# A change to a kernel

A Trainium2 kernel in Tile. Each change is traced through the code before it is run; then its result is given, and at the end why.

## The inputs

From the reference program:

~~~python
D_MODEL = 2048
BATCH = 1
SEQ = 512
DEPTH = 1
DEC_BATCH = 8
DEC_SEQ = 4
PAST_LEN = 2048
PAGE_SIZE = 128
N_META = 16
WINDOW = 128
BLOCK = 128
A_HEADS = 16
A_KV_HEADS = 4
A_GROUP = A_HEADS // A_KV_HEADS
A_HEAD_DIM = 64
A_ROT_DIM = A_HEAD_DIM // 4
A_ROPE_THETA = 500000.0
A_WIDTH = A_HEADS * A_HEAD_DIM
A_KV_WIDTH = A_KV_HEADS * A_HEAD_DIM
R_HEADS = 8
R_KEY_DIM = 128
R_VAL_DIM = 256
R_QK_WIDTH = R_HEADS * R_KEY_DIM
R_V_WIDTH = R_HEADS * R_VAL_DIM
R_ROPE_THETA = 10000.0
R_CHUNK = 128
EPS = 1e-6
GN_EPS = 1e-5
NEG_INF = -1e30
SPLITS = (A_WIDTH, A_KV_WIDTH, A_KV_WIDTH, A_WIDTH, R_QK_WIDTH, R_QK_WIDTH, R_V_WIDTH, R_V_WIDTH, D_MODEL, D_MODEL)
SPLIT_POINTS = tuple(int(s) for s in np.cumsum(SPLITS)[:-1])
IN_WIDTH = sum(SPLITS)
kernel_name = "hybrid_swa_sink_retention_meta_step"
_first_inputs = setup_inputs
_narrow_inputs = setup_inputs
~~~

The reference program's inputs, by name, type and shape:

~~~text
x_prompt: float32 [1, 512, 2048]
x_sample: float32 [8, 4, 2048]
cache_win_k: float32 [1, 8, 128, 4, 64]
cache_win_v: float32 [1, 8, 128, 4, 64]
state_ret: float32 [1, 8, 8, 128, 256]
meta_tokens: float32 [16, 2048]
norm_gain: float32 [1, 2048]
w_in: float32 [1, 2048, 12800]
q_norm_gain: float32 [1, 64]
k_norm_gain: float32 [1, 64]
attn_sinks: float32 [1, 16]
ret_gn_gain: float32 [1, 2048]
ret_gn_bias: float32 [1, 2048]
w_branch_attn: float32 [1, 1024, 2048]
w_branch_ret: float32 [1, 2048, 2048]
w_out: float32 [1, 2048, 2048]
~~~

## The kernel

This version passes the check below. Parts that the changes do not touch are left out, as marked.

~~~python
from contextlib import ExitStack
import numpy as np
import concourse.bass as bass
import concourse.tile as tile
from concourse import mybir
from concourse._compat import with_exitstack
F32 = mybir.dt.float32
F32R = mybir.dt.float32r
AF = mybir.ActivationFunctionType
ALU = mybir.AluOpType
AX = mybir.AxisListType
P = 128
D = 2048
NK = 16
SEQ = 512
NS = 32
NM = 16
TF = 560
TC = 544
NEG = -1e30
RH = 8
LG = np.log(1.0 - np.exp(np.linspace(np.log(1.0 / 32), np.log(1.0 / 512), RH))).astype(np.float32)
C_QA, C_KA, C_VA, C_ZA = 0, 1024, 1280, 1536
C_QR, C_KR, C_VR, C_ZR, C_GA, C_GR = 2560, 3584, 4608, 6656, 8704, 10752
def rope_angles(pos, rot, theta):
    half = rot // 2
    arg = np.float32(-np.log(theta) * 2.0) * np.arange(half, dtype=np.float32) / np.float32(rot)
    inv = np.exp(arg.astype(np.float64))
    ang = pos.astype(np.float32)[:, None] * inv.astype(np.float32)[None, :]
    a = ang.astype(np.float64)
    return np.cos(a).astype(np.float32), np.sin(a).astype(np.float32)
def shape_tables():
    f = np.float32
    t = {}
    t["c_ident"] = np.eye(P, dtype=f)
    pos = np.concatenate([16 + np.arange(SEQ), 2048 + np.tile(np.arange(4), 8), np.arange(NM)])
    pad = np.zeros(5 * P, np.int64)
    pad[:TF] = pos
    c, s = rope_angles(pad, 16, 500000.0)
    cc = np.concatenate([c, c], 1).reshape(5, P, 16).transpose(1, 0, 2)
    ss = np.concatenate([-s, s], 1).reshape(5, P, 16).transpose(1, 0, 2)
    t["c_arope"] = np.ascontiguousarray(np.stack([cc, ss], 1)).reshape(P, 160)
    c, s = rope_angles(pos, 128, 10000.0)
    t["c_rcos"] = np.ascontiguousarray(np.concatenate([c, c], 1).T)
    t["c_rsin"] = np.ascontiguousarray(np.concatenate([s, -s], 1).T)
    q = np.arange(P)[:, None]
    j = np.arange(P)[None, :]
    t["c_mask"] = np.concatenate(
        [np.where(j > q, 0, NEG), np.zeros((P, NM)), np.where(j <= q, 0, NEG), np.zeros((P, NM))],
        1).astype(f)
    sm = np.full((8, P, 176), NEG, f)
    for b in range(8):
        for g in range(4):
            for r in range(32):
                row = 32 * g + r
                tt = r % 4
                if r >= 16:
                    sm[b, row] = 0
                    continue
                sm[b, row, :128] = np.where(np.arange(128) > tt, 0, NEG)
                sm[b, row, 128 + 4 * b:128 + 4 * b + tt + 1] = 0
                sm[b, row, 160:176] = 0
    t["c_smask"] = sm
    sel = np.zeros((16, P), f)
    for g in range(4):
        for r in range(16):
            sel[4 * g + r // 4, 32 * g + r] = 1
    t["c_sel"] = sel
    lg = LG.astype(np.float64)
    ks = 128.0 ** -0.5
    rel = np.arange(P)[None, :] - np.arange(P)[:, None]
    dec = np.where(rel[None] >= 0, np.exp(np.maximum(rel, 0)[None] * lg[:, None, None]), 0.0) * ks
    qd = np.exp((np.arange(P)[None, :] + 1.0) * lg[:, None])
    t["c_dec"] = dec.astype(f)
    t["c_qdec"] = qd.astype(f)
    sd = np.zeros((RH, P, P), np.float64)
    for b in range(8):
        for t1 in range(4):
            for t2 in range(t1 + 1):
                col = 32 * (b % 4) + 4 * (b // 4) + t1
                for r in range(3):
                    sd[:, 32 * r + 4 * b + t2, col] = np.exp((t1 - t2) * lg) * ks
    t["c_sdec"] = sd.astype(f)
    wk = np.zeros((P, 2, RH), np.float64)
    wk[:, 0] = np.exp((127.0 - np.arange(P))[:, None] * lg[None]) * ks
    wk[:96, 1] = np.exp((3.0 - np.arange(96) % 4)[:, None] * lg[None]) * ks
    wk[96:112, 1] = np.exp((15.0 - np.arange(16))[:, None] * lg[None]) * ks
    mb = ((np.arange(P)[:, None] % 32) // 4 == np.arange(8)[None, :]) & (np.arange(P) < 96)[:, None]
    t["c_small"] = np.concatenate([wk.reshape(P, 16), mb], 1).astype(f)
    return t
TABLES = shape_tables()
@with_exitstack
def hybrid_step(ctx: ExitStack, tc: tile.TileContext, A, O):
    nc = tc.nc
    NSLOT = 50
    NLATE = 27
    NRAW = 6
    NSPL = 6
    W_AHEAD = 3
    NACT = 4
    LAG = 2
    D2, D3, D4, DQ = 2, 4, 3, 5
    ctx.enter_context(tc.manual_schedule())
    const = ctx.enter_context(tc.tile_pool(name="const", bufs=1))
    slotp = ctx.enter_context(tc.tile_pool(name="slotp", bufs=NSLOT))
    spl = ctx.enter_context(tc.tile_pool(name="spl", bufs=NSPL))
    k4 = ctx.enter_context(tc.tile_pool(name="k4", bufs=NRAW))
    sm = ctx.enter_context(tc.tile_pool(name="sm", bufs=3))
    dram = ctx.enter_context(tc.tile_pool(name="dram", bufs=1, space=bass.MemoryType.DRAM))
    st_setup, st_att, st_ret = ExitStack(), ExitStack(), ExitStack()
    pmain = ctx.enter_context(tc.tile_pool(name="pmain", bufs=2, space=bass.MemoryType.PSUM))
    psetup = st_setup.enter_context(tc.tile_pool(name="psetup", bufs=4, space=bass.MemoryType.PSUM))
    att = st_att.enter_context(tc.tile_pool(name="att", bufs=1))
    pools = {}
    def slot(dt=F32, name="slot"):
        return slotp.tile([P, TF], dt, tag="slot", name=name)
    def t4(dt=F32, name="t4"):
        return k4.tile([P, 1024], dt, tag="k4", name=name)
    def psb(name="psb"):
        return pools["side"].tile([P, 512], F32, tag="ps", name=name)
    def psmain(name="pm"):
        return pmain.tile([P, 2, 512], F32, tag="pm", name=name)
    def cst(shape, name, src=None, dt=F32):
        t = const.tile(shape, dt, name=name)
        if src is not None:
            nc.sync.dma_start(t, src)
        return t
    def tr(out, in_, n=P):
        nc.tensor.transpose(out, in_, ident[:n, :n])
    def split(hi, lo, src, eng=nc.vector):
        nc.scalar.activation(out=hi, in_=src, func=AF.Copy)
        eng.tensor_tensor(out=lo, in0=src, in1=hi.bitcast(F32), op=ALU.subtract)
    def r3(ap, n):
        return ap.rearrange("p (a n) -> p a n", n=n)
    a_scr = dram.tile([8, P, TC], F32, name="a_scr")
    m_scr = dram.tile([NK, P, TC], F32, name="m_scr")
    g_scr = dram.tile([NK, P, TC], F32, name="g_scr")
    r_scr = dram.tile([NK, P, TC], F32, name="r_scr")
    s_scr = dram.tile([NK, P, TC], F32, name="s_scr")
    nhalf = cst([P, 16], "nhalf")
    nc.gpsimd.memset(nhalf, -0.5)
    ss = cst([P, 5, 4], "xss")
    nc.gpsimd.memset(ss, 0.0)
    xparts = [[] for _ in range(5)]
    xp = A["x_prompt"][0].rearrange("(i p) d -> i p d", p=P)
    def load_x(i, cs=range(4)):
        for c in cs:
            t = slot(name="xin")
            nc.sync.dma_start(t[:, :512], xp[i][:, c * 512:c * 512 + 512])
            xparts[i].append(t[:, :512])
    ident = const.tile([P, P], F32, name="ident")
    gains_r = const.tile([48, P], F32, name="gains_r")
    def load_ext():
        xparts[4] = []
        for c in range(2):
            t = t4(name="xext")
            cs = slice(c * 1024, c * 1024 + 1024)
            nc.sync.dma_start(t[0:NS], A["x_sample"].rearrange("b t d -> (b t) d")[:, cs])
            nc.sync.dma_start(t[NS:48], A["meta_tokens"][:, cs])
            xparts[4] += [t[:48, :512], t[:48, 512:1024]]
    def rsqrt(out, in_, scale, eps, n):
        p = in_.shape[0]
        nc.vector.tensor_scalar(out=out, in0=in_, scalar1=scale, scalar2=eps, op0=ALU.mult, op1=ALU.add)
        nc.gpsimd.tensor_tensor(out=out, in0=out, in1=nhalf[:p, :n], op=ALU.pow)
    gains = cst([P, 48], "gains")
    xrs = cst([P, 5], "xrs")
    def sq(i, c):
        n = P if i < 4 else 48
        junk = att.tile([P, 512], F32, name="xjunk", bufs=2)
        x = xparts[i][c]
        if c % 2 == 0:
            nc.scalar.activation(out=junk[:n, :512], in_=x, func=AF.Square, accum_out=ss[:n, i, c:c + 1])
        else:
            nc.vector.scalar_tensor_tensor(out=junk[:n, :512], in0=x, scalar=1.0, in1=x, op0=ALU.mult,
                                           op1=ALU.mult, accum_out=ss[:n, i, c:c + 1])
    def norm(i):
        n = P if i < 4 else 48
        r = xrs[:, i:i + 1]
        nc.vector.tensor_reduce(out=r, in_=ss[:, i], axis=AX.X, op=ALU.add)
        rsqrt(r, r, 1.0 / D, 1e-6, 1)
        for c in range(4):
            x = xparts[i][c]
            if c == 3:
                nc.scalar.activation(out=x, in_=x, func=AF.Copy, scale=r[:n])
            else:
                nc.vector.tensor_scalar(out=x, in0=x, scalar1=r[:n], scalar2=None, op0=ALU.mult)
    XH, XL = [], []
    def make_x(k, half):
        if half == 0:
            XH.append(slot(F32R, "xh"))
            XL.append(slot(F32R, "xl"))
        px = psetup.tile([P, 512], F32, tag="px", name="px")
        c0, c1 = (0, 256) if half == 0 else (256, TF)
        for i in ((0, 1) if half == 0 else (2, 3, 4)):
            n = P if i < 4 else 48
            o = i * P - c0
            tr(px[:, o:o + n], xparts[i][k // 4][:, (k % 4) * P:(k % 4) * P + P], n)
        h, l = XH[k][:, c0:c1], XL[k][:, c0:c1]
        g = gains[:, k:k + 1]
        nc.scalar.activation(out=h, in_=px[:, :c1 - c0], func=AF.Copy, scale=g)
        nc.vector.scalar_tensor_tensor(out=l, in0=px[:, :c1 - c0], scalar=g, in1=h.bitcast(F32),
                                       op0=ALU.mult, op1=ALU.subtract)
    def start(j0, j1):
        load_x(0)
        nc.sync.dma_start(ident, A["c_ident"])
        for i, nm in enumerate(("norm_gain", "ret_gn_gain", "ret_gn_bias")):
            nc.sync.dma_start(gains_r[16 * i:16 * i + 16], A[nm].rearrange("o (k p) -> (o k) p", p=P))
        load_x(1)
        run_load(j0, 0)
        run_load(j0, 1)
        run_load(j1, 0)
        load_x(2)
        load_ext()
        load_x(3)
        run_load(j1, 1)
        for t, src in late_loads:
            nc.sync.dma_start(t, src)
        pg = psetup.tile([P, 512], F32, tag="px", name="pg")
        tr(pg[:, :48], gains_r, 48)
        nc.vector.tensor_copy(gains, pg[:, :48])
        for i in range(2):
            for c in range(4):
                sq(i, c)
            norm(i)
        for j in (j0, j1):
            j.cuts = ((0, 256), (256, TF))
        for k in range(3):
            make_x(k, 0)
        run_split(j0, 0)
        plan = {2: "20 21", 4: "22 23", 6: "n2", 9: "40 41", 10: "42 43", 11: "n4", 14: "30 31", 15: "32 33"}
        for k in range(NK):
            if k + 3 < NK:
                make_x(k + 3, 0)
            if k >= LAG:
                run_mm(j0, k - LAG, (0,))
            for o in plan.get(k, "").split():
                if o[0] == "n":
                    norm(int(o[1]))
                else:
                    sq(int(o[0]), int(o[1]))
            if k in (1, 5, 8):
                run_split(j0, {1: 1, 5: 2, 8: 3}[k], nc.gpsimd)
            if k in (9, 11):
                run_split(j1, {9: 0, 11: 1}[k], nc.gpsimd)
        norm(3)
        for k in range(NK - LAG, NK):
            run_mm(j0, k, (0,))
        for k in range(3):
            make_x(k, 1)
        j1.ahead = 8
        for k in range(j1.ahead):
            run_mm(j1, k, (0,))
        for k in range(NK):
            run_mm(j0, k, (1,))
            if k + 3 < NK:
                make_x(k + 3, 1)
            if k in (8, 13):
                run_split(j1, {8: 2, 13: 3}[k], nc.gpsimd)
        st_setup.close()
        pools["side"] = ctx.enter_context(tc.tile_pool(name="pside", bufs=4, space=bass.MemoryType.PSUM))
        j0.evac(None)
    late_loads = []
    def lcst(shape, name, src, pool=const):
        t = pool.tile(shape, F32, name=name)
        late_loads.append((t, src))
        return t
    mask = lcst([P, 288], "mask", A["c_mask"], pool=att)
    arope = lcst([P, 2, 5, 1, 16], "arope", A["c_arope"].rearrange("p (s a o d) -> p s a o d", s=2, a=5, o=1), pool=att)
    small = lcst([P, 24], "small", A["c_small"])
    qkg = att.tile([P, 2, 1, 64], F32, name="qkg")
    late_loads.append((qkg[:, 0], A["q_norm_gain"].unsqueeze(0).to_broadcast([P, 1, 64])))
    late_loads.append((qkg[:, 1], A["k_norm_gain"].unsqueeze(0).to_broadcast([P, 1, 64])))
    sinkb = lcst([P, 16], "sinkb", A["attn_sinks"].to_broadcast([P, 16]))
    sinkr = att.tile([P, 1], F32, name="sinkr")
    sel = lcst([16, P], "sel", A["c_sel"], pool=att)
    sinkc = lcst([16, 1], "sinkc", A["attn_sinks"].rearrange("o h -> h o"), pool=att)
    class Job:
        def __init__(self, w, c0, nk, rhs, n, evac, pre=None, need=None, kdone=None):
            self.w, self.c0, self.nk, self.rhs, self.n, self.evac = w, c0, nk, rhs, n, evac
            self.pre, self.need, self.kdone, self.cuts, self.ahead = pre, need, kdone, None, 0
            self.banked, self.tile = False, None
            self.ps, self.raw = None, None
            self.nsteps = nk // 4
    class Pair:
        STEPS = ((1, 0, True), (6, 1, True), (5, 2, True), (7, 1, False), (2, 0, False), (4, 1, False), (3, 2, False))
        nsteps = 7
        bank = 0
        def __init__(self, w, c0, nk, rhs, n, evac, pre=None, need=None, func=AF.Copy):
            self.w, self.c0, self.nk, self.rhs, self.n, self.evac = w, c0, nk, rhs, n, evac
            self.pre, self.need, self.func = pre, need, func
            self.raw, self.wsp = {}, {}
            self.y, self.got = None, 0
    pair_banks = []
    borrowed = [3]
    def pair_load(job, q):
        f, k = ((0, 0), (1, 0), (1, 1), (0, 1))[q]
        kh = job.nk // 2
        t = t4(name="wraw")
        wv = job.w[k * kh * P:(k + 1) * kh * P, job.c0 + f * P:job.c0 + f * P + P].rearrange("(k p) c -> p k c", p=P)
        nc.sync.dma_start(r3(t[:, :kh * P], P), wv)
        job.raw[q] = t[:, :kh * P]
        job.got += 1
    def wsum(out, a, b):
        nc.vector.tensor_tensor(out=out, in0=a, in1=b, op=ALU.add)
    def pair_sum(job, s):
        n = job.nk // 2 * P
        r = job.raw
        if s == 0:
            r["x"] = t4(name="wsum")[:, :n]
            wsum(r["x"], r[0], r[1])
        elif s == 1:
            wsum(r[0], r["x"], r[2])
        elif s == 2:
            wsum(r[1], r[1], r[2])
        elif s == 3:
            wsum(r[0], r[0], r[3])
    def pair_split(job, s):
        n = job.nk // 2 * P
        r = job.raw
        if s == 0:
            pair_sum(job, 0)
        src = r[0] if s < 2 else r.pop({2: 1, 3: "x", 4: 3, 5: 2, 6: 0}[s])
        hi, lo = (spl.tile([P, 1024], F32R, tag="spl", name="wspl")[:, :n] for _ in range(2))
        split(hi, lo, src)
        job.wsp[s] = r3(hi, P), r3(lo, P)
        pair_sum(job, s + 1)
    def pair_step(job, s):
        if s == 0:
            if not pair_banks:
                pair_banks.extend(psb(f"pp{i}") for i in range(4))
            c = Pair.bank
            Pair.bank += 3
            job.ps = [pair_banks[(c + i) % 4][:, :job.n] for i in range(3)]
            job.y = job.pre()
        n = job.n
        form, bank, fresh = Pair.STEPS[s]
        wh, wl = job.wsp.pop(s)
        kh = job.nk // 2
        seq = [(wh, k, q) for k in range(kh) for q in range(2)] + [(wl, k, 0) for k in range(kh)]
        for i, (w, k, q) in enumerate(seq):
            nc.tensor.matmul(job.ps[bank], w[:, k], job.rhs(form, k)[q], start=fresh and i == 0,
                             stop=i == len(seq) - 1, skip_group_check=True)
            if i % 6 == 5:
                clock[0] += 1
                side_step()
        a, b, d = job.ps
        (y0a, y0b), (y1a, y1b) = ((y[:, :n], y[:, n:2 * n]) for y in job.y)
        if s == 0:
            nc.scalar.activation(out=y1a, in_=a, func=AF.Copy)
        elif s == 1:
            nc.vector.tensor_tensor(out=y0b, in0=b, in1=y1a, op=ALU.add)
        elif s == 3:
            nc.vector.tensor_tensor(out=y1b, in0=b, in1=y1a, op=ALU.add)
            nc.vector.scalar_tensor_tensor(out=y1b, in0=d, scalar=-1.0, in1=y1b, op0=ALU.mult, op1=ALU.subtract)
        elif s == 4:
            nc.scalar.activation(out=y0a, in_=a, func=job.func)
        elif s == 5:
            nc.vector.scalar_tensor_tensor(out=y1a, in0=b, scalar=-1.0, in1=y1a, op0=ALU.mult, op1=ALU.subtract)
        elif s == 6:
            nc.vector.tensor_tensor(out=y0b, in0=d, in1=y0b, op=ALU.add)
        job.evac(s)
    def run_load(job, hf):
        if isinstance(job, Pair):
            return pair_load(job, hf)
        if hf == 0:
            job.raw, job.wsp = job.raw or {}, {}
        raw = t4(name="wraw")
        wv = job.w[hf * 8 * P:(hf + 1) * 8 * P, job.c0:job.c0 + P].rearrange("(k p) c -> p k c", p=P)
        nc.sync.dma_start(r3(raw, P), wv)
        job.raw[hf] = raw
    def run_split(job, s, eng=nc.vector):
        if isinstance(job, Pair):
            return pair_split(job, s)
        if s == 0 and job.pre:
            job.pre()
        src = r3(job.raw[s // 2], P)[:, 4 * (s % 2):4 * (s % 2) + 4]
        wt = spl.tile([P, 2, 4, P], F32R, tag="spl", name="wspl")
        hi, lo = wt[:, 0], wt[:, 1]
        split(hi, lo, src, eng)
        job.wsp[s] = hi, lo
        if s % 2 == 1:
            job.raw.pop(s // 2)
    def run_mm(job, k, hs=(0, 1)):
        if k == 0 and not job.ps:
            if job.banked:
                job.ps = [pair_banks[(Pair.bank + h) % 4] for h in range(2)]
                Pair.bank += 2
            else:
                t = job.tile = psmain("pproj")
                job.ps = [t[:, h] for h in range(2)]
        ps = job.ps
        cuts = job.cuts or ((0, job.n), (job.n, 2 * job.n))
        wh, wl = (w[:, k % 4] for w in job.wsp[k // 4])
        xh, xl = job.rhs(k)
        st, en = k == 0, k == job.nk - 1
        for w, x, a, e in ((wh, xh, st, False), (wh, xl, False, False), (wl, xh, False, en)):
            for h in hs:
                c0, c1 = cuts[h]
                nc.tensor.matmul(ps[h][:, :c1 - c0], w, x[:, c0:c1], start=a, stop=e)
    waiting, active = [], []
    clock = [0]
    def side_add(gen, delay=2):
        waiting.append([gen, clock[0] + delay])
    def side_step(nact=NACT, force=False):
        while waiting and len(active) < nact:
            active.append(waiting.pop(0))
        best = None
        for e in list(active):
            if e[1] <= clock[0] or force:
                if best is None or e[1] < best[1]:
                    best = e
                if not force:
                    break
        if best is None:
            return bool(active)
        try:
            d = next(best[0])
            best[1] = clock[0] + (d or 2)
        except StopIteration:
            active.remove(best)
        return True
    def side_drain(cond=lambda: False):
        while not cond() and (active or waiting):
            side_step(force=True)
    def run_jobs(jobs):
        steps = [(j, s) for j in jobs for s in range(j.nsteps)]
        loads = [(j, h) for j in jobs for h in range(4 if isinstance(j, Pair) else j.nsteps // 2)]
        start(jobs[0], jobs[1])
        loaded, done_ = 4, 8
        def held(job, s):
            return 2 if isinstance(job, Pair) else 1
        def lacking(job, s):
            return isinstance(job, Pair) and job.got < (3 if s < 2 else 4)
        def load_more():
            nonlocal loaded
            while loaded < len(loads):
                job = loads[loaded][0]
                live = sum(len(j.raw) for j in seen if j.raw)
                if isinstance(job, Pair):
                    spare = any(isinstance(j, Pair) and j.raw and not j.begun for j in seen + [job])
                    if live + spare >= NRAW - borrowed[0]:
                        return
                elif live >= 3:
                    return
                if job not in seen:
                    job.begun = False
                    job.raw = {}
                    seen.append(job)
                run_load(*loads[loaded])
                loaded += 1
        seen = [jobs[0], jobs[1]]
        for i, (j, s) in enumerate(steps):
            if i < 4:
                continue
            while done_ <= min(i + W_AHEAD, len(steps) - 1):
                if sum(held(*steps[q]) for q in range(i, done_ + 1)) > NSPL:
                    break
                load_more()
                if lacking(*steps[done_]):
                    if done_ > i:
                        break
                    side_drain(lambda: done.get("late"))
                    load_more()
                run_split(*steps[done_])
                steps[done_][0].begun = True
                done_ += 1
                load_more()
            seen[:] = [q for q in seen if q.raw or not getattr(q, "begun", True)]
            if isinstance(j, Pair):
                if s == 0 and j.need:
                    side_drain(j.need)
                pair_step(j, s)
                continue
            if s == 0 and j.need:
                side_drain(j.need)
            for k in range(4 * s, 4 * s + 4):
                run_mm(j, k, (1,) if k < j.ahead else (0, 1))
                if j.kdone:
                    j.kdone(k)
                if k == j.nk - 1:
                    j.evac(j.ps if j.banked else j.tile[:, :, :j.n])
                clock[0] += 1
                side_step()
                if k % 2:
                    side_step()
    def xr(k):
        return XH[k], XL[k]
    def evac_copy(ps, dst, n):
        nc.scalar.activation(out=r3(dst[:, :2 * n], n), in_=ps, func=AF.Copy)
    KH, KL = [None] * 4, [None] * 4
    done = {}
    rt = {}
    kxT = att.tile([P, 2, 48], F32, name="kxT")
    V4 = att.tile([P, 1024], F32, name="v4a")
    V4v = r3(V4, 256)
    vx = att.tile([48, 256], F32, name="vx")
    vz = att.tile([P, 4, 2, 64], F32, name="vz")
    nc.gpsimd.memset(vz, 0.0)
    vms = att.tile([P, 4, P], F32R, name="vms")
    qz = att.tile([P, 1024], F32, name="qz")
    qzv = qz.rearrange("p (b g c) -> p b g c", b=8, g=4)
    nc.gpsimd.memset(qz, 0.0)
    szs = att.tile([P, 8, 32], F32, name="szs")
    def to_tokens(raw, next_):
        kt = att.tile([P, 5, P], F32, tag="kt", name="kt", bufs=2)
        pa, pb = psb("pta"), psb("ptb")
        for i in range(4):
            tr(pa[:, i * P:i * P + P], raw[:, i * P:i * P + P])
        w = next_
        tr(pb[:w, :P], raw[:, SEQ:SEQ + w])
        nc.gpsimd.memset(kt[:, 4], 1.0)
        nc.scalar.activation(out=kt[:, 0:4], in_=r3(pa, P), func=AF.Copy)
        nc.vector.tensor_copy(kt[:w, 4], pb[:w, :P])
        return kt
    def norm_rope(kt, which):
        kv = kt.rearrange("p a (h d) -> p (a h) d", d=64)
        k4d = kt.rearrange("p a (h d) -> p a h d", d=64)
        sq = att.tile([P, 10, 64], F32, tag="sq", name="sq", bufs=1)
        nc.scalar.activation(out=sq, in_=kv, func=AF.Square)
        rs = sm.tile([P, 10, 1], F32, name="rs")
        rs2 = rs.rearrange("p a o -> p (a o)")
        nc.vector.tensor_reduce(out=rs2, in_=sq, axis=AX.X, op=ALU.add)
        rsqrt(rs2, rs2, 1.0 / 64, 1e-6, 10)
        yield 6
        nc.vector.tensor_tensor(out=kv, in0=kv, in1=rs.to_broadcast([P, 10, 64]), op=ALU.mult)
        nc.vector.tensor_tensor(out=kv, in0=kv, in1=qkg[:, which].to_broadcast([P, 10, 64]), op=ALU.mult)
        t1 = att.tile([P, 5, 2, 16], F32, name="rt1")
        t2 = att.tile([P, 5, 2, 16], F32, name="rt2")
        cc = arope[:, 0].to_broadcast([P, 5, 2, 16])
        nc.vector.tensor_tensor(out=t1, in0=k4d[:, :, :, 0:16], in1=cc, op=ALU.mult)
        for a, b in ((0, 8), (8, 0)):
            s = arope[:, 1, :, :, a:a + 8].to_broadcast([P, 5, 2, 8])
            nc.vector.tensor_tensor(out=t2[:, :, :, a:a + 8], in0=k4d[:, :, :, b:b + 8], in1=s, op=ALU.mult)
        nc.vector.tensor_tensor(out=k4d[:, :, :, 0:16], in0=t1, in1=t2, op=ALU.add)
    def k_side(n, raw):
        kt = to_tokens(raw, 48)
        yield 3
        yield from norm_rope(kt, 1)
        yield 6
        pk, pe = [psb("pk"), psb("pk2")], psb("pke")
        for i in range(4):
            o = pk[i // 2]
            c = 144 * (i % 2)
            tr(o[:, c:c + P], kt[:, i])
            if i < 3:
                nc.tensor.transpose(o[:, c + P:c + 144], kt[NS:48, 4], ident[NS:48, NS:48])
        tr(pe[:, :48], kt[:48, 4], 48)
        nc.vector.tensor_copy(kxT[:, n], pe[:, :48])
        for j in range(2):
            kh, kl = (att.tile([P, TF], F32R, tag="kk", name=q, bufs=8) for q in ("kh", "kl"))
            src = slice(64 * j, 64 * j + 64)
            for d in (slice(0, 64), slice(64, 128)):
                for c, w in ((0, 288), (288, 272)):
                    nc.scalar.activation(out=kh[d, c:c + w], in_=pk[c // 288][src, :w], func=AF.Copy)
            for d in (slice(0, 64), slice(64, 128)):
                for c, w in ((0, 288), (288, 272)):
                    nc.vector.tensor_tensor(out=kl[d, c:c + w], in0=pk[c // 288][src, :w],
                                            in1=kh[d, c:c + w].bitcast(F32), op=ALU.subtract)
# ... lines 559 to 564 left out
    def v_side(n, raw):
        pa, pb = psb("pva"), psb("pvb")
        for i in range(4):
            tr(pa[:, i * P:i * P + P], raw[:, i * P:i * P + P])
        tr(pb[:48, :P], raw[:, SEQ:TF])
        yield
        cs = slice(n * P, n * P + P)
# ... lines 572 to 585 left out
    def pair_side(i, raw, get_sz):
# ... lines 587 to 595 left out
        Q = []
# ... lines 597 to 612 left out
    def block_side(i, blk, Q, st, get_sz):
        g = i // 2
        nkeys = 272 if blk else 144
        c0 = 144 * (blk - 1) if blk else 0
        m0 = 0 if blk else 144
        ko, mo = (144, P) if blk else (0, P)
        tt = slot(name="ptile")
        pt3 = r3(tt[:, :2 * nkeys], nkeys)
        mx = sm.tile([P, 2], F32, name="mx")
        sums = sm.tile([P, 2], F32, name="sums")
        for j in range(2):
            ps = psb("psc")
            lq = Q[j][:, blk * P:blk * P + P]
            nc.tensor.matmul(ps[:, :nkeys], lq, KH[g][:, c0:c0 + nkeys], start=True, stop=False)
            nc.tensor.matmul(ps[:, :nkeys], lq, KL[g][:, c0:c0 + nkeys], start=False, stop=True)
            nc.vector.tensor_tensor_reduce(out=pt3[:, j], in0=ps[:, :nkeys], in1=mask[:, m0:m0 + nkeys],
                                           scale=0.125, scalar=sinkb[:, 2 * i + j:2 * i + j + 1],
                                           op0=ALU.add, op1=ALU.max, accum_out=mx[:, j:j + 1])
        yield 2
        nmx = sm.tile([P, 2], F32, name="nmx")
        es = sm.tile([P, 2], F32, name="es")
# ... lines 634 to 645 left out
        pc = sm.tile([P, 4, 2, NM], F32, tag="s512", name="pc", bufs=9)
        nc.gpsimd.tensor_copy(pc, pt3[:, :, mo:mo + NM].unsqueeze(1).to_broadcast([P, 4, 2, NM]))
        yield D3
        pT = psb("pT")
# ... lines 650 to 653 left out
        PT = slot(name="PT")
        a0 = 0 if blk else P
        nc.scalar.activation(out=r3(PT[:, :512], 256)[:, :, a0:], in_=r3(pT, 256)[:, :, a0:], func=AF.Copy)
        yield D4
# ... lines 658 to 663 left out
        for src, rh in ((V4v[:, max(blk - 1, 0), gs], 0), (V4v[:, blk, gs], P)):
            if rh == 0 and blk == 0:
                continue
            for j in range(2):
                o = po[64 * j:64 * j + 64, blk * P:blk * P + P]
                nc.tensor.matmul(o, src, PT[:, j * 256 + rh:j * 256 + rh + P],
                                 start=("s", j) not in st, stop=False, skip_group_check=True)
                st["s", j] = True
        pM = psb("pM")
# ... lines 673 to 680 left out
        yield 4
        nc.tensor.matmul(po, vms[:, g], st["ms"][:, :512], start=False, stop=True, skip_group_check=True)
        sz = get_sz()
        nc.vector.tensor_tensor(out=sz[:, :512], in0=po, in1=sz[:, :512], op=ALU.mult)
        nc.gpsimd.tensor_copy(szs[:, i], sz[:, 512:TC])
        nc.sync.dma_start(a_scr[i][:, 0:512], sz[:, :512])
        done["o", i] = True
    def sample_load(b2):
        t, m = att.tile([P, 1024], F32, name="kvc", bufs=2), slot(name="smk")
        tv = t.rearrange("p (s b d) -> p s b d", s=2, b=2)
        for q, nm in enumerate(("k", "v")):
            nc.sync.dma_start(tv[:, q], A["cache_win_" + nm][0, 2 * b2:2 * b2 + 2].rearrange("b p h d -> p b (h d)"))
        mv = r3(m[:, :352], 176)
        nc.sync.dma_start(mv, A["c_smask"][2 * b2:2 * b2 + 2].rearrange("b p n -> p b n"))
        return tv[:, 0], tv[:, 1], mv
    smp = []
    def sample_work(bb, st):
        for b in range(bb, 8, 2):
# ... lines 699 to 711 left out
            mx = sm.tile([P, 1], F32, name="smx")
            sums = sm.tile([P, 1], F32, name="ssum")
            nmx = sm.tile([P, 1], F32, name="snmx")
            es = sm.tile([P, 1], F32, name="ses")
# ... lines 716 to 728 left out
            PT = slot(name="sPT")
# ... lines 730 to 735 left out
            for g in range(4):
                o = po[32 * g:32 * g + 32, 64 * b:64 * b + 64]
                nc.tensor.matmul(o, PT[:, 32 * g:32 * g + 32], vcv[:, bb, 64 * g:64 * g + 64], start=True, stop=False)
                nc.tensor.matmul(o, PT[:48, P + 32 * g:P + 32 * g + 32], vx[:, 64 * g:64 * g + 64],
                                 start=False, stop=True)
            st["n"] += 1
            if st["n"] in (2, 4):
                smp.append(sample_load(len(smp)))
    def sample_side():
# ... lines 745 to 764 left out
        oas = att.tile([P, 8, 8, 4], F32, tag="oas", name="oas", bufs=1)
# ... lines 766 to 781 left out
        pools["ret"] = st_ret.enter_context(tc.tile_pool(name="ret", bufs=1))
        for i in range(2):
            rt["qp", i] = pools["ret"].tile([P, 4, 32], F32, name=f"qpad{i}")
            rt["qd", i] = pools["ret"].tile([P, 2, 4, 32], F32, name=f"qpd{i}")
            nc.gpsimd.memset(rt["qp", i], 0.0)
            nc.gpsimd.memset(rt["qd", i], 0.0)
        for i in range(3):
            rt["rep", i] = pools["ret"].tile([P, P], F32, name=f"rep{i}")
            nc.gpsimd.memset(rt["rep", i], 0.0)
        done["ret"] = True
    def copy_windows():
        for nm in ("k", "v"):
            nc.sync.dma_start(O[f"win_{nm}_sample"][0, :, 0:124], A[f"cache_win_{nm}"][0, :, 4:128])
    w_in = A["w_in"][0]
    def job_raw(c0, n, after):
        def ev(ps):
            t = slot(name="raw")
            if job.cuts:
                for h, (a, b) in enumerate(job.cuts):
                    nc.scalar.activation(out=t[:, a:b], in_=job.ps[h][:, :b - a], func=AF.Copy)
            else:
                evac_copy(ps, t, n)
            side_add(after(t), 3)
        job = Job(w_in, c0, NK, xr, n, ev)
        return job
    szt = {}
    def job_act(c0, func, store):
        def ev(ps):
            t = slot(name="sz")
            nc.scalar.activation(out=r3(t[:, :TC], 272), in_=ps, func=func)
            store(t)
        return Job(w_in, c0, NK, xr, 272, ev)
# ... lines 814 to 818 left out
    def mark(fn):
        jobs[-1].evac = (lambda e: (lambda ps: (e(ps), fn())))(jobs[-1].evac)
# ... lines 821 to 826 left out
    def load_rope():
        rt["c"], rt["s"] = slot(name="rcos"), slot(name="rsin")
        nc.sync.dma_start(rt["c"][:, :TF], A["c_rcos"])
        nc.sync.dma_start(rt["s"][:, :TF], A["c_rsin"])
    mark(load_rope)
    def job_rope(c0, n, store):
        def ev(ps):
            o, t = slot(name="rot"), slot(name="rtmp")
            c, s = r3(rt["c"][:, :2 * n], n), r3(rt["s"][:, :2 * n], n)
            ov, tv = r3(o[:, :2 * n], n), r3(t[:, :2 * n], n)
            nc.vector.tensor_tensor(out=ov, in0=ps, in1=c, op=ALU.mult)
            nc.vector.tensor_tensor(out=tv[0:64], in0=ps[64:128], in1=s[64:128], op=ALU.mult)
            nc.vector.tensor_tensor(out=tv[64:128], in0=ps[0:64], in1=s[0:64], op=ALU.mult)
            nc.gpsimd.tensor_tensor(out=o[:, :2 * n], in0=o[:, :2 * n], in1=t[:, :2 * n], op=ALU.add)
            store(o)
        return Job(w_in, c0, NK, xr, n, ev)
    def ret_side(h, R):
# ... lines 844 to 848 left out
        def r512(dt=F32, name="r512"):
            return rp_.tile([P, P], dt, tag="r512", name=name, bufs=7)
        def r1k(dt=F32, name="r1k"):
            return rp_.tile([P, 256], dt, tag="r1k", name=name, bufs=15)
        def r2k(dt=F32, name="r2k"):
            return rp_.tile([P, 512], dt, tag="r2k", name=name, bufs=7)
# ... lines 855 to 865 left out
        for t, src in zip(reps, (kT, R["v"][0], R["v"][1])):
            nc.gpsimd.tensor_copy(r3(t[:, 0:96], NS), src[:, 512:TC].unsqueeze(1).to_broadcast([P, 3, NS]))
            nc.gpsimd.tensor_copy(t[:, 96:112], src[:, TC:TF])
        yield 4 if h else 8
        pk, pe = psb("rk"), psb("rke")
        for c in range(4):
# ... lines 872 to 892 left out
        qd = r2k(name="qd")
        nc.gpsimd.tensor_tensor(out=r3(qd, P), in0=r3(qT[:, :512], P),
                                in1=qdc.unsqueeze(1).to_broadcast([P, 4, P]), op=ALU.mult)
        qs = qT[:, 512:TC].rearrange("p (a b t) -> p a b t", a=2, t=4)
        for a in range(2):
            nc.gpsimd.tensor_copy(qp[:, :, 4 * a:4 * a + 4], qs[:, a])
            nc.gpsimd.tensor_tensor(out=qpd[:, a, :, 4 * a:4 * a + 4], in0=qs[:, a],
                                    in1=qdc[:, 0:4].unsqueeze(1).to_broadcast([P, 4, 4]), op=ALU.mult)
        yield 3
        innh, innl, qdh, qdl = (r2k(F32R, q) for q in ("innh", "innl", "qdh", "qdl"))
        nc.scalar.activation(out=innh, in_=inn, func=AF.Copy)
        nc.gpsimd.tensor_tensor(out=innl, in0=inn, in1=innh.bitcast(F32), op=ALU.subtract)
        nc.scalar.activation(out=qdh, in_=qd, func=AF.Copy)
        nc.gpsimd.tensor_tensor(out=qdl, in0=qd, in1=qdh.bitcast(F32), op=ALU.subtract)
        kwm = rp_.tile([P, 1024], F32R, name="kwm")
        kwv = r3(kwm, P)
        nc.gpsimd.tensor_tensor(out=kwv, in0=kst.bitcast(F32).unsqueeze(1).to_broadcast([P, 8, P]),
                                in1=small[:, 16:24].unsqueeze(2).to_broadcast([P, 8, P]), op=ALU.mult)
        Vh, Vl = t4(F32R, "rvh"), rp_.tile([P, 1024], F32R, name="rvl", bufs=1)
# ... lines 912 to 937 left out
        def split_state(c):
            Sh[c], Sl[c] = r1k(F32R, "Sh"), r1k(F32R, "Sl")
            split(Sh[c], Sl[c], S[c])
# ... lines 941 to 946 left out
        for c2 in range(2):
            pu = psb("ru")
            for c in (2 * c2, 2 * c2 + 1):
                cs = slice(c * P, c * P + P)
                o = pu[:, (c % 2) * 256:(c % 2) * 256 + 256]
                nc.tensor.matmul(o, kwh[:, cs], Vhv[:, c], start=True, stop=False)
                nc.tensor.matmul(o, kwh[:, cs], Vlv[:, c], start=False, stop=False)
                nc.tensor.matmul(o, kwl[:, cs], Vhv[:, c], start=False, stop=True)
            for c in (2 * c2, 2 * c2 + 1):
                S[c + 1] = r1k(name="S")
# ... lines 957 to 964 left out
        pos = psb("rso")
        nc.tensor.matmul(pos[:, :256], itr, vst, start=True, stop=False, skip_group_check=True)
        for b in range(8):
            r = 32 * (b % 4)
            nc.tensor.matmul(pos[r:r + 8, :256], qpd[:, b // 4, b % 4, 0:8], Sts[b // 4][:, b % 4], start=False,
                             stop=b >= 4, skip_group_check=True)
        yield 3
# ... lines 972 to 981 left out
        on = rp_.tile([P, 1024], F32, name="on")
        onv = r3(on, 256)
        ons = r1k(name="ons")
        def gnorm(srcs, dsts):
            k = len(srcs)
            st = sm.tile([P, 2, 6], F32, name="gst")
            mv = sm.tile([P, 2, 2], F32, name="gmv")
            rs = sm.tile([P, 2], F32, name="grs")
# ... lines 990 to 1023 left out
        if h == RH - 1:
            yield 1
            st_ret.close()
            pools["late"] = ctx.enter_context(tc.tile_pool(name="late", bufs=NLATE))
            done["late"] = True
            borrowed[0] = 0
    for h in range(RH):
        R = {"v": {}}
# ... lines 1032 to 1034 left out
            def ev(ps, R=R, n=n, h=h):
                t = slot(name="rvraw")
                evac_copy(ps, t, 280)
                R["v"][n] = t
                if n == 1:
                    side_add(ret_side(h, R))
            jobs.append(Job(w_in, C_VR + (2 * h + n) * P, NK, xr, 280, ev))
    RHI, RLO, AH, AL = [], [], [], []
    def late(dt=F32, name="late"):
        return pools["late"].tile([P, TC], dt, tag="late", name=name)
    def load_split(scr, n, hs, ls, cond, alloc=slot):
        while not cond():
            yield
        ahead = []
        for k in range(n + 2):
            if k < n:
                t = slot(name="ld")
                nc.sync.dma_start(t[:, :TC], scr[k])
                ahead.append(t)
                yield
            if k >= 2:
                t = ahead[k - 2]
                h, l = alloc(F32R, "fh"), alloc(F32R, "fl")
                split(h[:, :TC], l[:, :TC], t[:, :TC])
# ... lines 1059 to 1061 left out
    XF = []
    NPLAIN = 8
    free_late = [NLATE]
    def xtile(name):
        if free_late[0]:
            free_late[0] -= 1
            return late(F32R, name)
        return slot(F32R, name)
    def sum_forms(b11, b12, b21, b22, u, t):
        h = 272
        nc.vector.tensor_tensor(out=u[:, :h], in0=b11, in1=b12, op=ALU.subtract)
        nc.vector.scalar_tensor_tensor(out=u[:, h:TC], in0=u[:, :h], scalar=-1.0, in1=b22, op0=ALU.mult,
                                       op1=ALU.subtract)
        nc.vector.tensor_tensor(out=t[:, :h], in0=b22, in1=b12, op=ALU.subtract)
        nc.vector.scalar_tensor_tensor(out=t[:, h:TC], in0=u[:, h:TC], scalar=-1.0, in1=b21, op0=ALU.mult,
                                       op1=ALU.subtract)
    def x_forms():
# ... lines 1079 to 1081 left out
        for k in range(8):
# ... lines 1083 to 1093 left out
            for src, (p, q) in ((u, (5, 6)), (t, (7, 4))):
                hi, lo = xtile("xfh"), xtile("xfl")
                split(hi[:, :TC], lo[:, :TC], src[:, :TC])
                f[p] = hi[:, :h], lo[:, :h]
                f[q] = hi[:, h:TC], lo[:, h:TC]
                yield 1
            XF.append(f)
    pending = []
    def flush():
        while pending:
            pending.pop(0)()
    def gate_pair(c0, func, scr, n, gate=None):
        t = {}
        def pre():
            t["y"] = [slot(name="gy") for _ in range(2)]
            return t["y"]
        def store(i):
            y = t["y"][i][:, :TC]
            if gate:
                nc.vector.tensor_tensor(out=y, in0=y, in1=t["r"][i][:, :TC], op=ALU.mult)
            nc.sync.dma_start(scr[n + i], y)
        def last():
            y = t["y"][0][:, 272:TC]
            nc.scalar.activation(out=y, in_=y, func=func)
            store(0)
        def steps(s):
# ... lines 1120 to 1125 left out
            if s == 6:
# ... lines 1127 to 1129 left out
                if job is gates[-1]:
                    last()
                else:
                    pending.append(last)
            if s == 0 and job is gates[-1]:
                side_add(load_split(a_scr, 8, AH, AL, lambda: True, late))
        job = Pair(w_in, c0 + n * P, NK, lambda p, k: XF[k][p], 272, steps, pre=pre,
                   need=lambda: len(XF) == 8, func=func)
        return job
    def gate_store(n):
        def f(t):
            r = slot(name="rv")
            nc.sync.dma_start(r[:, :TC], r_scr[n])
            nc.vector.tensor_tensor(out=t[:, :TC], in0=t[:, :TC], in1=r[:, :TC], op=ALU.mult)
            nc.sync.dma_start(r_scr[n], t[:, :TC])
        return f
# ... lines 1146 to 1154 left out
    def ftile(dt, name):
        if free_slots[0]:
            free_slots[0] -= 1
            return slot(dt, name)
        return late(dt, name)
    RF = []
    def load_forms(scr, nkh, forms):
        h = 272
        borrowed[0] = 2
        for k in range(nkh):
# ... lines 1165 to 1175 left out
            for src, (p, q) in ((t2, (2, 3)), (u, (5, 6)), (t, (7, 4))):
                hi, lo = ftile(F32R, "fh"), ftile(F32R, "fl")
                split(hi[:, :TC], lo[:, :TC], src[:, :TC])
                f[p] = hi[:, :h], lo[:, :h]
                f[q] = hi[:, h:TC], lo[:, h:TC]
                yield 3
            forms.append(f)
        borrowed[0] = 0
    def job_ya(n):
        t = {}
        def pre():
            t[0] = slot(name="sga")
            nc.sync.dma_start(t[0][:, :TC], s_scr[n])
        def ev(ps):
            tv = r3(t[0][:, :TC], 272)
            nc.vector.tensor_tensor(out=tv, in0=ps, in1=tv, op=ALU.mult)
            nc.sync.dma_start(m_scr[n], t[0][:, :TC])
        return Job(A["w_branch_attn"][0], n * P, 8, lambda k: (AH[k], AL[k]), 272, ev, pre=pre,
                   need=lambda: len(AH) == 8)
# ... lines 1195 to 1199 left out
    MH, ML = [], []
    def mtile(name):
        return slot(F32R, name)
    def split_m(k):
        h, l = mtile("mh"), mtile("ml")
        split(h[:, :TC], l[:, :TC], M32[k][:, :TC])
        MH.append(h)
        ML.append(l)
    def job_yr(q):
        t = {}
        end = q == NK // 2 - 1
        def pre():
            t["y"] = [late(name="y") for _ in range(2)]
            return t["y"]
        def fetch():
            t["s"], t["m"] = [slot(name="sgl") for _ in range(2)], [late(name="m1l") for _ in range(2)]
            for i in range(2):
                nc.sync.dma_start(t["s"][i][:, :TC], g_scr[2 * q + i])
                nc.sync.dma_start(t["m"][i][:, :TC], m_scr[2 * q + i])
        def finish(i):
            y, m = t["y"][i][:, :TC], t["m"][i][:, :TC]
            nc.vector.tensor_tensor(out=y, in0=y, in1=t["s"][i][:, :TC], op=ALU.mult)
            nc.vector.tensor_tensor(out=m, in0=m, in1=y, op=ALU.add)
            if q in AWAY:
                nc.sync.dma_start(m_scr[2 * q + i], m)
            else:
                M32[2 * q + i] = t["m"][i]
        def steps(s):
# ... lines 1228 to 1247 left out
    AWAY = (4, 5)
# ... lines 1249 to 1251 left out
    OF = []
    NPO = 4
# ... lines 1254 to 1256 left out
    def otile(name):
        if free_out[0]:
            free_out[0] -= 1
            return slot(F32R, name)
        return late(F32R, name)
    def out_forms():
# ... lines 1263 to 1266 left out
        for k in range(8):
# ... lines 1268 to 1274 left out
            for src, (p, q) in ((u, (5, 6)), (t, (7, 4))):
                hi, lo = otile("ofh"), otile("ofl")
                split(hi[:, :TC], lo[:, :TC], src[:, :TC])
                f[p] = hi[:, :h], lo[:, :h]
                f[q] = hi[:, h:TC], lo[:, h:TC]
                yield 2
            OF.append(f)
        borrowed[0] = 0
    def out_load(n):
        cs = slice(n * P, n * P + 256)
        x = [late(name="xres") for _ in range(2)]
        for i in range(2):
            nc.sync.dma_start(r3(x[i][:, :512], 256),
                              A["x_prompt"][0, 256 * i:256 * i + 256, cs].rearrange("(b p) c -> p b c", p=P))
        xs = slot(name="xs")
        nc.sync.dma_start(xs[:NS, :256], xsm[:, cs])
        return x + [xs]
# ... lines 1292 to 1331 left out
    def job_out(n):
        def ev(ps):
            y = oy[n] = late(name="oy")
            for h in range(2):
                nc.scalar.activation(out=y[:, 272 * h:272 * h + 272], in_=ps[h][:, :272], func=AF.Copy)
            if n % 2:
                side_add(out_side(n - 1, [oy.pop(n - 1), oy.pop(n)], ox.pop(n - 1)))
            else:
                ox[n] = out_load(n)
        job = Job(A["w_out"][0], n * P, NK, lambda k: (MH[k], ML[k]), 272, ev, need=lambda: len(MH) == NK)
        job.banked = True
        return job
    def out_pair(n):
        t = {}
        def pre():
            t["y"] = [late(name="oy") for _ in range(2)]
            return t["y"]
        def steps(s):
            if s == 2:
                t["x"] = out_load(n)
            if n == NK - 2:
                if s == 5:
                    side_add(out_last(n, t["y"], t["x"]), 4)
                if s == 6:
                    done["last"] = True
            elif s == 6:
                side_add(out_side(n, t["y"], t["x"]), 4)
        return Pair(A["w_out"][0], n * P, NK, lambda p, k: OF[k][p], 272, steps, pre=pre, need=lambda: len(OF) == 8)
    mark_last = jobs[-1].evac
    def with_forms(s):
        mark_last(s)
        if s == 6:
            side_add(out_forms())
# ... lines 1365 to 1371 left out
_INS = ["x_prompt", "x_sample", "cache_win_k", "cache_win_v", "state_ret", "meta_tokens", "norm_gain", "w_in",
        "q_norm_gain", "k_norm_gain", "attn_sinks", "ret_gn_gain", "ret_gn_bias", "w_branch_attn",
        "w_branch_ret", "w_out"]
_OUTS = [("y_prompt", (1, 512, 2048)), ("y_sample", (8, 4, 2048)), ("win_k_prompt", (1, 1, 128, 4, 64)),
# ... lines 1376 to 1378 left out
def kernel(**inputs):
    import concourse.bacc as bacc
    from concourse.bass_utils import run_bass_kernel_spmd
    nc = bacc.Bacc("TRN2", target_bir_lowering=False, num_devices=1, dynamic_dma_scratch_size=1024)
    arrays, ins, outs = {}, {}, {}
    for name in _INS:
        arrays[name] = np.ascontiguousarray(inputs[name])
    arrays.update(TABLES)
    for name, a in arrays.items():
        ins[name] = nc.dram_tensor(name, a.shape, mybir.dt.from_np(a.dtype), kind="ExternalInput").ap()
    for name, shape in _OUTS:
        outs[name] = nc.dram_tensor("o_" + name, shape, F32, kind="ExternalOutput").ap()
# ... lines 1391 to 1395 left out
~~~

## The check

Each version is built for the chip and then run in the instruction-level simulator with its race detector on. The run must end, and the outputs must be finite and agree with the reference within bounds. A version can fail by a data race, a semaphore race, a deadlock, NaN or inf, wrong values, a read of memory that it has not written, or a refusal by the build. The simulator fills memory that was never written with NaN and refuses most reads of bytes that still belong to an earlier tile. Tile gives a tile its slot at its first write; tiles of one tag take their slots in the order in which the code first writes them, while other ready work may be reordered; a deadlock over slots is found when the kernel is built.

## Change 1, to the kernel above

~~~diff
--- before.py
+++ after.py
@@ -211,8 +211,8 @@
         run_load(j1, 0)
         load_x(2)
         load_ext()
+        run_load(j1, 1)
         load_x(3)
-        run_load(j1, 1)
         for t, src in late_loads:
             nc.sync.dma_start(t, src)
         pg = psetup.tile([P, 512], F32, tag="px", name="pg")
@@ -222,6 +222,7 @@
             for c in range(4):
                 sq(i, c)
             norm(i)
+        j1.spare = 2
         for j in (j0, j1):
             j.cuts = ((0, 256), (256, TF))
         for k in range(3):
@@ -240,22 +241,21 @@
                     sq(int(o[0]), int(o[1]))
             if k in (1, 5, 8):
                 run_split(j0, {1: 1, 5: 2, 8: 3}[k], nc.gpsimd)
-            if k in (9, 11):
-                run_split(j1, {9: 0, 11: 1}[k], nc.gpsimd)
+            if k in (9, 11, 13):
+                run_split(j1, {9: 0, 11: 1, 13: 2}[k], nc.gpsimd)
         norm(3)
         for k in range(NK - LAG, NK):
             run_mm(j0, k, (0,))
         for k in range(3):
             make_x(k, 1)
-        j1.ahead = 8
+        j1.ahead = 16
+        run_split(j1, 3, nc.gpsimd)
         for k in range(j1.ahead):
             run_mm(j1, k, (0,))
         for k in range(NK):
             run_mm(j0, k, (1,))
             if k + 3 < NK:
                 make_x(k + 3, 1)
-            if k in (8, 13):
-                run_split(j1, {8: 2, 13: 3}[k], nc.gpsimd)
         st_setup.close()
         pools["side"] = ctx.enter_context(tc.tile_pool(name="pside", bufs=4, space=bass.MemoryType.PSUM))
         j0.evac(None)
@@ -278,7 +278,7 @@
         def __init__(self, w, c0, nk, rhs, n, evac, pre=None, need=None, kdone=None):
             self.w, self.c0, self.nk, self.rhs, self.n, self.evac = w, c0, nk, rhs, n, evac
             self.pre, self.need, self.kdone, self.cuts, self.ahead = pre, need, kdone, None, 0
-            self.banked, self.tile = False, None
+            self.banked, self.tile, self.spare = False, None, 0
             self.ps, self.raw = None, None
             self.nsteps = nk // 4
     class Pair:
@@ -374,8 +374,11 @@
         if s == 0 and job.pre:
             job.pre()
         src = r3(job.raw[s // 2], P)[:, 4 * (s % 2):4 * (s % 2) + 4]
-        wt = spl.tile([P, 2, 4, P], F32R, tag="spl", name="wspl")
-        hi, lo = wt[:, 0], wt[:, 1]
+        if s < 4 - job.spare:
+            wt = spl.tile([P, 2, 4, P], F32R, tag="spl", name="wspl")
+            hi, lo = wt[:, 0], wt[:, 1]
+        else:
+            hi, lo = (r3(att.tile([P, TF], F32R, tag="kk", name="wspk", bufs=8)[:, :512], P) for _ in range(2))
         split(hi, lo, src, eng)
         job.wsp[s] = hi, lo
         if s % 2 == 1:
~~~

### Trace

1. The hunks in order.
 - `start`, loads: `run_load(j1, 1)` moves ahead of `load_x(3)`. It touches pool k4 (tag k4, 6 slots), pool slotp (tag slot, 50 slots) and the sync DMA queue.
 - `start`: `j1.spare = 2` is new, a plain Python attribute.
 - `start`, first k loop: `run_split(j1, 2, nc.gpsimd)` is added at k = 13.
 - `start`, after the first loop: `j1.ahead` goes from 8 to 16, and `run_split(j1, 3, nc.gpsimd)` comes before the j1 matmuls. The splits at k = 8 and 13 of the second loop go.
 - `Job.__init__`: `self.spare` defaults to 0.
 - `run_split`: for `s >= 4 - job.spare`, hi and lo are two tiles of tag kk in pool att (8 slots of [128, 560] F32R) instead of one spl tile.

2. Load order. k4 tiles are requested as j0.0, j0.1, j1.0, xext, xext, j1.1, which is six tiles for NRAW = 6. `load_ext()` still precedes `run_load(j1, 1)`, so the tag's order is unchanged and no load waits for a slot. `load_x(3)` takes four slot tiles. Counting slotp: 4*4 = 16 xin plus 16 XH plus 16 XL is 48 of 50, so these loads wait for no slot. Each consumer waits for its own tile's DMA under Tile's dependencies, not for queue position. The move changes only timing.

3. Which branch does each split take? For j0, spare is 0 and `s < 4` holds for s = 0..3: spl. For j1, s = 0, 1 satisfy `s < 2`: spl. s = 2, 3 go to kk. Later Jobs with nk = 16 have s up to 3 and those with nk = 8 have s up to 1, all below 4: spl. A Pair has no `spare`, but `return pair_split(job, s)` leaves before the attribute is read. `j1.spare = 2` runs before any j1 split (first at k = 9). For every Job, `__init__` unpacks three values into three names.

4. Shapes. `att.tile([P, TF], F32R, ...)[:, :512]` is [128, 512], and `r3(..., P)` makes it [128, 4, 128]. `src = r3(job.raw[s // 2], P)[:, 4 * (s % 2):...]` is [128, 4, 128] as well. `run_mm` takes `w[:, k % 4]`, a contiguous [128, 128], as before. The generator runs its body twice, so hi and lo are separate tiles. ACT writes hi as F32R. GpSimd writes lo from `src` and `hi.bitcast(F32)`, all in SBUF, so nothing of GpSimd's touches PSUM. Each kk slot takes 2240 bytes, and the shape, dtype and bufs equal those in `k_side`, so the pool does not grow. Columns 512 to 559 stay unwritten in these tiles, and no matmul reads them: k % 4 ends at column 511.

5. Is the data for splits 2 and 3 present? Both read `job.raw[1]`, written by the DMA of `run_load(j1, 1)`. Split 2 does not pop it (`if s % 2 == 1`), split 3 pops it afterwards. Split 1 at k = 11 has popped raw[0]. Each index is popped once.

6. Trips through `start`. First loop: k = 1, 5, 8 split j0 (spl tiles 2, 3, 4); k = 9 and 11 split j1 s = 0, 1 (spl tiles 5, 6); k = 13 takes kk tiles 1 and 2. After the loop, split 3 takes kk tiles 3 and 4. Then `run_mm(j1, k, (0,))` for k = 0..15 needs wsp[0..3], all existing now. At k = 12 wsp[3] is the one just made. The rhs is `x[:, 0:256]`, written by the half-0 `make_x` calls, whose last (k = 15) was issued at loop trip 12.

7. Can PE, ACT and GpSimd wait in a circle? PE's j1 k = 12 matmul waits for lo of split 3 on GpSimd, which waits for hi on ACT. Before hi, ACT has the copies of `make_x(0..2, 1)`, whose transposes precede the j1 matmuls on PE. Those transposes wait for `norm(3)`, issued earlier. GpSimd earlier holds only splits and the small pow and memset work. kk tiles 1 to 4 are the first of eight slots, so they wait for nobody. Every edge points back in issue order.

8. PSUM. j0 and j1 each take one `psmain` tile, two for pmain's bufs = 2, as before. j1's half 0 lies in bank 0 of its tile and half 1 in bank 1 (`[P, 2, 512]`). The half-0 group runs from start at k = 0 to stop at k = 15 with no gap. Half 1 begins in `run_jobs`, where `(1,) if k < j.ahead` is now true for all sixteen trips. At k = 0 the test `not job.ps` is false, so no new tile is made. The `first_mm` flag clears bits only in the bank it targets, as the Trainium skill's page on PSUM says, so half 1's start leaves half 0 intact. Half 0 is computed once: k = 0..15 in `start`, none in `run_jobs`.

9. Do the matmul counts of half 1 hold? In `run_jobs`, i = 0..3 are skipped, then i = 4..7 cover j1 with k = 0..15 and rhs `x[:, 256:560]`. Those columns come from `make_x(k, 1)`, complete for k = 15 at trip 12 of the second loop. The evacuation at k = 15 follows both groups' stops, and Tile orders the reader after the matmuls.

10. The spl pool afterwards. Six tiles fill it. The seventh is jobs[2] s = 0, requested at i = 5 (done_ = 8 must be at most i + 3). It can use j0's first slot, free after j0's half-1 matmul k = 3, issued in `start`. The two spl tiles formerly taken by j1 s = 2, 3 are absent, so pressure falls. `held` still counts those steps, an over-count that can only delay a split: at i = 5 the sum over q = 5..8 is 4, below 6, so the split goes ahead. `loaded, done_ = 4, 8` still matches four loads and eight splits, and raws are all popped before `seen` is counted, so `live` starts at 0.

11. The kk pool afterwards is the main concern: can the keys' eight tiles clash with the four borrowed ones? `k_side` takes kh, kl for j = 0, 1, four tiles per n, eight in all, and these must stay for the attention. The first `k_side` takes kk tiles 5 to 8, the four untouched slots, even if its side work runs between j1's steps. The second takes tiles 9 to 12, so it needs slots 1 to 4, read last by j1's half-1 matmuls k = 8..15. `k_side` is reached through `side_add(after(t), 3)` in a job's evacuation. j0's evacuation adds one side; any other job's comes at or after j1's, which follows `run_mm(j, 15, (1,))`. So tiles 9 to 12 are written only in code after j1's last read.

12. Can that reuse race or deadlock? The ACT copy into kh waits for the release of the old tile, which depends on all its accessors: PE matmuls already in the stream. Those matmuls need XH/XL and split data only, nothing from the side work. No return edge is visible, and no race since Tile emits that wait. The list building the first jobs (lines 814 to 818) is left out, but the argument holds for either placing of the two key jobs. Lines 559 to 564 of `k_side` are left out, and block_side shows KH and KL indexed by g = 0..3, matching eight tiles. Whether unseen lines use tag kk otherwise cannot be told.

13. Pool lifetime. att is opened before `start` and closes through `st_att`, with arrival of `pools["ret"]` in `sample_side` (partly left out). j1's readers of kk end at step 7 of the job list, well before the attention that needs the same pool ends. Closing psetup in `start` touches none of the moved work.

14. Weighing. No fault was found. The riskiest new access is the reuse of kk slots 1 to 4 by the second `k_side` after j1's weight halves. It closes on `side_add(after(t), 3)`, reached only from an evacuation that follows j1's final matmul, with slots 5 to 8 enough for the first. Next is the split accumulation of j1, closed by `(1,) if k < j.ahead` with separate banks. The forecast is that the version passes, with a small doubt for unseen users of tag kk.

Verdict before the run: it passes the check (chance of passing: 91 in 100).

### Result

The version passed the check.

## Why change 1 passed

A near version deadlocked:

~~~text
DeadlockException: Deadlock detected!
Tile wspl_401 (needed by I-402, InstActivation from kernel.py::131) is waiting for a slot of tag 'spl' of pool 'spl' (bufs=6); all of that tag's slots are held by wspl_225, wspl_242, wspl_294, wspl_334, wspl_351, wspl_385.
Tile wraw_687 (needed by I-688, InstDMACopy from kernel.py::368) is waiting for a slot of tag 'k4' of pool 'k4' (bufs=6); all of that tag's slots are held by wraw_153, wraw_657, wraw_659, wraw_661, xext_147, xext_150.
If the tiles on a line above must be live at the same time, raise bufs= for their tag or give some of them another tag.
  line 1390, in kernel: with tile.TileContext(nc) as tc:
~~~

From that version to this one:

~~~diff
--- before.py
+++ after.py
@@ -223,4 +223,5 @@
                 sq(i, c)
             norm(i)
+        j1.spare = 2
         for j in (j0, j1):
             j.cuts = ((0, 256), (256, TF))
@@ -278,5 +279,5 @@
             self.w, self.c0, self.nk, self.rhs, self.n, self.evac = w, c0, nk, rhs, n, evac
             self.pre, self.need, self.kdone, self.cuts, self.ahead = pre, need, kdone, None, 0
-            self.banked, self.tile = False, None
+            self.banked, self.tile, self.spare = False, None, 0
             self.ps, self.raw = None, None
             self.nsteps = nk // 4
@@ -374,6 +375,9 @@
             job.pre()
         src = r3(job.raw[s // 2], P)[:, 4 * (s % 2):4 * (s % 2) + 4]
-        wt = spl.tile([P, 2, 4, P], F32R, tag="spl", name="wspl")
-        hi, lo = wt[:, 0], wt[:, 1]
+        if s < 4 - job.spare:
+            wt = spl.tile([P, 2, 4, P], F32R, tag="spl", name="wspl")
+            hi, lo = wt[:, 0], wt[:, 1]
+        else:
+            hi, lo = (r3(att.tile([P, TF], F32R, tag="kk", name="wspk", bufs=8)[:, :512], P) for _ in range(2))
         split(hi, lo, src, eng)
         job.wsp[s] = hi, lo
~~~

The risk is the six-slot tag `spl`. j0's four splits and j1's s = 0 and 1 take all six before k = 13. The first slot is free only after j0's half-1 matmuls k = 0..3, which come later and need `make_x(k, 1)` copies on ACT.

In the near version the s = 2 split also drew on `spl`. The message shows this: `wspl_401`, needed by an `InstActivation`, waits while six `wspl` tiles hold every slot. That is likely the hi copy at k = 13. Its ACT copy stands before the half-1 `make_x` copies, so the release waits for ACT and ACT waits for the release. `wraw_687` is likely the consequence: `wraw_153` awaits j1's last split, and `xext_147` and `xext_150` await the half-1 transposes.

With `j1.spare = 2`, `if s < 4 - job.spare` sends s = 2 and 3 to tag `kk`, whose first four of eight slots are empty. The second `k_side` reuses them only after an evacuation that follows j1's last matmul. The earlier passing kernel was protected by splitting j1's s = 2 at k = 8 of the second loop, after the first slot's readers had been issued. The rule, a slot is reused only after its old tile's readers, is Tile's, and the message confirms it.

The trace in hindsight. The forecast was right. Steps 6 and 7 decided it: step 6 counts six `spl` tiles, then two `kk` tiles at k = 13 and two more after the loop, and step 7 finds no edge pointing forward. Step 11 closes the reuse: four borrowed tiles plus eight from two `k_side` calls make twelve for eight slots, with slots 5 to 8 serving the first call. The trace did not spell out that a seventh `spl` tile there would close a circle, which the near run shows. Steps 12 and 13 leaned partly on left-out lines, namely other users of `kk` and the closing of `att`; the result settles both for the simulator's check and nothing about the chip.

To carry over. When a weight split is moved ahead of the matmuls that free its tag's oldest slot, count the tiles of that tag live at the new place; if some go to another tag, check that its later users come after the borrowed tiles' last readers.
